# A change to a kernel

A Trainium2 kernel in raw Bass. Each change is traced through the code before it is run; then its result is given, and at the end why.

## The inputs

From the reference program:

~~~python
D_MODEL = 1024
BATCH = 1
SEQ = 256
DEPTH = 2
GRID_W = 64
CTX_LEN = 256
NORM_EPS = 1e-6
ROPE_BASE = 10000.0
NEG_INF = -1e30
A_HEADS = 8
A_KV_HEADS = 2
A_HEAD_DIM = 64
WINDOW = 128
A_BLOCK = 128
B_WIDTH = 512
B_GROUPS = 4
B_CHUNK = 128
C_HEADS = 8
C_Q_LORA = 384
C_KV_LORA = 256
C_NOPE = 64
C_ROPE = 32
C_V = 64
C_BLOCK = 128
D_WIDTH = 512
D_CONV = 3
N_EXPERTS = 16
EXPERT_FF = 1024
EC_FACTOR = 2
A_Q_W = A_HEADS * A_HEAD_DIM
A_KV_W = A_KV_HEADS * A_HEAD_DIM
EVEN_CTX_COLS = 2 * A_KV_W
EVEN_IN = EVEN_CTX_COLS + A_Q_W + 2 * B_WIDTH
EVEN_OUT = A_Q_W + B_WIDTH
ODD_CTX_COLS = C_KV_LORA + C_ROPE
ODD_IN = ODD_CTX_COLS + C_Q_LORA + 3 * D_WIDTH
ODD_OUT = C_HEADS * C_V + D_WIDTH
N_EVEN = (DEPTH + 1) // 2
N_ODD = DEPTH // 2
HEAD_DIM = 64
DIL_GROUPS = ((128, 1), (512, 4), (2048, 16))
HEADS_PER_DIL_GROUP = 4
N_HEADS_A = HEADS_PER_DIL_GROUP * len(DIL_GROUPS)
N_HEADS_B = 6
N_HEADS_C = 6
N_HEADS = N_HEADS_A + N_HEADS_B + N_HEADS_C
ROPE_THETA = 500000.0
def setup_inputs(seed=0):
    out = dict(first_inputs(seed))
    for name, value in second_inputs(seed + 1).items():
        if name != "x":
            out[name + "_2"] = value
    return out
def setup_inputs(seed=0):
    import zlib
    import numpy as np
    out = dict(_drawn_inputs(seed))
    spreads = {}
    factors = {'mod_b': 3.142,
     'norm2_g': 2.799,
     'ev_sink': 8.0,
     'ev_sgu_norm_g': 4.486,
     'od_q_norm_g': 8.0,
     'od_kv_norm_g': 8.0}
    for name, (base, spread) in spreads.items():
        noise = np.random.default_rng([zlib.crc32(name.encode()), seed]).standard_normal(out[name].shape)
        drawn = base * np.exp(spread * noise) if base else spread * noise
        out[name] = jnp.asarray(drawn.astype(out[name].dtype))
    for name, factor in factors.items():
        out[name] = (out[name] * factor).astype(out[name].dtype)
    return out
~~~

## The kernel

This version passes the check below. Parts that the changes do not touch are left out, as marked.

~~~python
from contextlib import ExitStack, contextmanager
import numpy as np
import concourse.bass as bass
from concourse import mybir
F32 = mybir.dt.float32
F32R = mybir.dt.float32r
ALU = mybir.AluOpType
ACT = mybir.ActivationFunctionType
AX = mybir.AxisListType
P = 128
D = 1024
SEQ = 256
TT = SEQ // P
KD = D // P
# ... lines 15 to 17 left out
SLOTS = 6
BANKS = 8
NCOL = CHUNK // KD
# ... lines 21 to 31 left out
Q_LORA, KV_LORA, KR = 384, 256, 32
ZA_W = KV_LORA + KR + Q_LORA
ZB_W = 3 * 512
OD_TAIL = ZA_W + ZB_W - 4 * NCOL
# ... lines 36 to 55 left out
ODZ_ORDER = (1, 2, 3, 4, 0)
# ... lines 57 to 61 left out
    return [(hd, kt) for hd in heads for kt in range(t + 1)]
def ab_keys_per_bank(kind, h, t):
# ... lines 64 to 80 stand in the diff
        del left[:1]
    assert not left
# ... lines 83 to 99 left out
def _tickets():
    n = 0
    def stage(name, keys):
        nonlocal n
        for k in (range(keys) if isinstance(keys, int) else keys):
            TICKET[name, k] = n
            n += 1
# ... lines 107 to 114 left out
    for layer in range(2):
        streams = 2 if layer == 0 else 1
        L = str(layer)
        if layer == 0:
            stage("mod0", range(MOD_EARLY))
            stage("modcol0", [0])
        else:
            stage("modrow1", 4)
# ... lines 123 to 130 stand in the diff
                    stage("modcol0", [1])
                else:
                    stage("modrow0", [x[1] - 1])
# ... lines 134 to 136 left out
            stage("evqk", 1 + EV_PAIRS)
            for what, *x in ev_schedule(ATT_LAGS):
                mixed("evatt", what, x)
# ... lines 140 to 149 stand in the diff
            stage("ukv", [(p, t) for p in range(2) for t in range(4)])
            stage("odkT", OD_HEADS)
            stage("odqT", OD_HEADS // 2)
# ... lines 153 to 184 left out
CHUNK_AT = {}
CHUNK_LAP = {}
def _chunks():
# ... lines 188 to 193 left out
    def repeated(name, first, times):
        nonlocal n
        per = n - first
        assert per % SLOTS == 0, (name, per)
        CHUNK_LAP[name] = per // SLOTS
        n = first + per * times
# ... lines 200 to 207 stand in the diff
    put("mix0", 2)
# ... lines 209 to 223 left out
    for which, j in FF_ORDER:
        CHUNK_AT[which, j] = n
        n += 1
# ... lines 227 to 232 stand in the diff
ATT_CHUNKS = [("qkv", c) for c in range(9)]
# ... lines 234 to 246 left out
PIECES = [(name, k, m) for name, k in ATT_CHUNKS + MLP_CHUNKS for m in range(PIECES_PER_CHUNK)]
# ... lines 248 to 250 left out
def split_order(chunks):
    before = None
    for name, k in chunks:
# ... lines 254 to 259 left out
        before = (name, k)
# ... lines 261 to 275 left out
    return _rope(8, (np.arange(SEQ, dtype=np.float32)[:, None] * inv.astype(np.float32)[None, :]).astype(np.float32))
def shape_constants():
# ... lines 278 to 287 left out
    shift = np.concatenate([(p == q - 1), (p == P - 1) & (q == 0), (p == q + 1), (p == 0) & (q == P - 1)], 1).astype(f)
# ... lines 289 to 298 left out
IDENT, TRI_LE, TRI_GE, ONES, IOTA = 0, 128, 256, 384, 512
# ... lines 300 to 304 left out
HT, XN, BC, MROW, MROW5 = 0, 4096, 11264, 13312, 14848
EV_CAT, EV_Z, EV_CATT = 0, 4096, 4096
# ... lines 307 to 312 stand in the diff
MOE_TMP, MIX_TMP = 6144, 19456
OD_HT, OD_KT, OD_ZA, OD_ZC, OD_CQT, OD_CKVT, OD_ZB, OD_KF, OD_ROPE = 0, 0, 4096, 5440, 6016, 6784, 7808, 7808, 10880
OD_QT, OD_S, OD_PT, OD_SHIFT, OD_CONVW, OD_Q, OD_CAT = 15360, 17408, 18944, 19968, 20480, 20480, 13312
# ... lines 316 to 322 left out
def program(nc, stream, base_c, small_c, ccols, x_in, modb, ev_pack, od_rope, od_pack, b2_masks, b2_rope, gains, out):
    with ExitStack() as ctx:
# ... lines 325 to 327 left out
        def sem(name):
            if name not in sems:
                sems[name] = ctx.enter_context(nc.semaphore(name))
            return sems[name]
# ... lines 332 to 337 left out
        A1, B1, A2, B2 = ([modc[:, layer, n] for layer in range(2)] for n in range(4))
# ... lines 339 to 342 left out
        slot_loaded = [sem(f"slot_loaded{s}") for s in range(SLOTS)]
# ... lines 344 to 346 left out
        def region(off, *shape):
            n = int(np.prod(shape))
            v = arena[:, off:off + n]
            if len(shape) == 2:
                return v.rearrange("p (a b) -> p a b", a=shape[0])
            if len(shape) == 3:
                return v.rearrange("p (a b c) -> p a b c", a=shape[0], b=shape[1])
            return v
        def parts(name, off, *shape):
            return nc.alloc_sbuf_tensor_at(name, [P, *shape], F32R, offset=arena_at + 4 * off)
# ... lines 357 to 363 left out
        def bank(name, key):
            return psum[TICKET[name, key] % BANKS]
        def chunk(name, k):
            return ring[:, CHUNK_AT[name, k] % SLOTS, :]
        def piece_of(name, k, m):
            n = PIECE_AT[name, k, m] % PIECE_BUFS
            if name == "up":
                src, kts, w = chunk(name, k).rearrange("p (k n) -> p k n", k=KD)[:, :, m * P:(m + 1) * P], KD, P
            else:
                kts = 1 if name == "down" else 2
                w = WO_PIECES[k] if name == "wo" else PIECE // kts
                src = chunk(name, k)[:, m * kts * w:(m + 1) * kts * w].rearrange("p (k n) -> p k n", k=kts)
            return src, *(v[:, n, 0:kts * w].rearrange("p (k n) -> p k n", k=kts) for v in (w_hi, w_lo))
        class Banks:
            def __init__(self, eng):
                self.eng, self.lap = eng, 0
            def filled(self, name, key):
                n = TICKET[name, key]
                self.eng.wait_ge(filled_sem[n % BANKS], self.lap + (n // BANKS + 1))
            def drained(self, name, key, back=0):
                n = TICKET[name, key]
                self.eng.wait_ge(drained_sem[n % BANKS], self.lap + (n // BANKS + 1 - back))
            def vacant(self, name, key):
                n = TICKET[name, key]
                if n >= BANKS:
                    self.eng.wait_ge(drained_sem[n % BANKS], self.lap + n // BANKS)
        def frees(name, key):
            return drained_sem[TICKET[name, key] % BANKS]
        def fills(name, key):
            return filled_sem[TICKET[name, key] % BANKS]
        class Steps:
            def __init__(self, eng, semaphore):
                self.eng, self.sem, self.base, self.n = eng, semaphore, 0, 0
            def add(self, ins):
                ins.then_inc(self.sem, 1)
# ... lines 399 to 401 left out
            def do(self, ins):
                self.add(ins)
                self.sync()
            @contextmanager
            def loop(self, times, per):
                before = self.base + self.n
# ... lines 408 to 411 left out
                self.base, self.n = before + times * per, 0
        mrow = region(MROW, 12 * P)
# ... lines 414 to 420 stand in the diff
        ev_s = [region(at, 512) for at in (EV_S, EV_S + 512, EV_S + 1024, EV_SGUW)]
        ev_pt = region(EV_PT, 2, 4, P)
        ev_win = region(EV_WIN, TT, 512)
        ev_sguw = region(EV_SGUW, 4, P)
        ev_sgug = region(EV_SGUG, 512)
# ... lines 426 to 431 left out
        od_za = region(OD_ZA, TT, ZA_W)
        od_zb = region(OD_ZB, TT, ZB_W)
# ... lines 434 to 441 left out
        od_s = [region(at, 512) for at in (OD_S, OD_S + 512, OD_S + 1024, OD_SHIFT)]
        od_pt = region(OD_PT, 2, 4, P)
        od_shift = region(OD_SHIFT, 4, P)
        od_convw = region(OD_CONVW, 3, 512)
        od_cos = region(OD_ROPE, TT, 16)
        od_sin = region(OD_ROPE + TT * 16, TT, 16)
        od_cat = region(OD_CAT, TT, D)
# ... lines 449 to 483 left out
        o_hi, o_lo = parts("hidden_high", B2_OH, KD, SEQ), parts("hidden_low", B2_OL, KD, SEQ)
        w_hi, w_lo = parts("weights_high", B2_WH, PIECE_BUFS, PIECE), parts("weights_low", B2_WL, PIECE_BUFS, PIECE)
        b2_amask = [region(B2_MASK, 384), region(B2_MASK + 384, 768)]
# ... lines 487 to 492 stand in the diff
        lg, lge, lgs = stat[:, 218:282], stat[:, 282:346], stat[:, 346:354]
# ... lines 494 to 498 left out
        ss2, rstd2 = stat[:, 538:544], stat[:, 544:550]
        root4, eps, idle = stat[:, 550:554], stat[:, 554:555], stat[:, 555:583]
        block = ctx.enter_context(nc.Block())
        @block.sync
        def _(sp):
            sp.dma_start(X[:, :, :], x_in).then_inc(sem("x_in"), 16)
            for s in range(SLOTS):
                sp.dma_start(ring[:, s, :], stream[s]).then_inc(slot_loaded[s], 16)
            rounds = N_CHUNKS // SLOTS
            with sp.Fori(1, rounds) as r:
                for s in range(SLOTS):
                    sp.wait_ge(slot_free[s], r)
                    sp.dma_start(ring[:, s, :], stream[bass.ds(r * SLOTS + s, 1)].rearrange("a p n -> (a p) n"))\
                        .then_inc(slot_loaded[s], 16)
            for s in range(N_CHUNKS - rounds * SLOTS):
                sp.wait_ge(slot_free[s], rounds)
                sp.dma_start(ring[:, s, :], stream[rounds * SLOTS + s]).then_inc(slot_loaded[s], 16)
# ... lines 516 to 519 left out
        def _(pool):
            def load(dst, src, name):
                pool.dma_start(dst, src).then_inc(sem(name), 16)
            load(sc[:, :, :], ccols, "c_in")
# ... lines 524 to 533 stand in the diff
            pool.wait_ge(sem("x_mix"), 12)
            load(final_g[0], gains[0], "fg_in")
# ... lines 536 to 541 left out
        def _(pe):
# ... lines 543 to 545 left out
            def mm(o, lhsT, rhs, start, stop, sig=None):
                ins = pe.matmul(o, lhsT, rhs, start=start, stop=stop)
                if sig is not None:
                    ins.then_inc(sig, 1)
                elif owed:
                    ins.then_inc(slot_free[owed.pop(0)], 1)
            def turn(o, in_, n=P, sig=None):
                ins = pe.transpose(o, in_, base[0:n, IDENT:IDENT + n])
                if sig is not None:
                    ins.then_inc(sig, 1)
                elif owed:
                    ins.then_inc(slot_free[owed.pop(0)], 1)
            def arrived(name, k):
                n = CHUNK_AT[name, k]
                pe.wait_ge(slot_loaded[n % SLOTS], state["chunk_lap"] * 16 + 16 * (n // SLOTS + 1))
            def used(name, k):
                owed.append(CHUNK_AT[name, k] % SLOTS)
# ... lines 563 to 565 left out
            def norm(name, xn, tiles, ready, count):
                for t in range(tiles):
                    pe.wait_ge(ready, count - tiles + t + 1)
                    for k in range(KD):
                        if t == 0:
                            b.vacant(name, k)
                        turn(bank(name, k)[:, t * P:(t + 1) * P], xn[:, t, k * P:(k + 1) * P],
                             sig=fills(name, k) if t == tiles - 1 else None)
            def product(name, key, lhs, rhs, kts, width, sig=True, col=0):
# ... lines 575 to 580 stand in the diff
                b.vacant(name, c)
                w = chunk(name, c).rearrange("p (k n) -> p k n", k=KD)
# ... lines 583 to 769 left out
            pe.wait_ge(sem("base_in"), 16)
# ... lines 771 to 791 stand in the diff
                b.vacant("sgu", t)
                for g in range(4):
                    mm(bank("sgu", t)[:, g * P:(g + 1) * P], ev_sguw[:, g, :], ev_z[:, t, 512 + g * P:512 + (g + 1) * P],
                       True, True, fills("sgu", t) if g == 3 else None)
            b.drained("evz", (3, 3))
# ... lines 797 to 826 left out
            for n in range(4):
# ... lines 828 to 835 stand in the diff
                for t in range(TT):
                    for d in range(2):
                        b.vacant("conv", (t, d))
                        o = bank("conv", (t, d))[:, :]
                        seam = t == 1 - d
# ... lines 841 to 858 stand in the diff
                for t in range(4):
                    src = od_za[:, t, :] if t < TT else od_zc[:, t - TT, :]
                    turn(bank("ckvT", j)[:, t * P:(t + 1) * P], src[:, j * P:(j + 1) * P],
# ... lines 862 to 910 left out
            pe.wait_ge(sem("conv_done"), TT)
# ... lines 912 to 1090 left out
        def _(act):
            b = Banks(act)
            squares = [0]
            def copy(o, i, sig=None):
                ins = act.activation(o, i, ACT.Copy)
                if sig is not None:
                    ins.then_inc(sig, 1)
            def root(v, width, sig):
                act.activation(v, v, ACT.Sqrt, bias=eps, scale=1.0 / width).then_inc(sig, 1)
            warm = [0]
            def warm_up(before):
                act.activation(ss[:, 0:1], eps, ACT.Sqrt).then_inc(sem("warm"), 1)
                act.wait_ge(sem("warm"), before + 1)
            def square_sums(x, junk, tiles, ready):
                warm_up(warm[0])
                warm[0] += 1
                for t in range(tiles):
# ... lines 1108 to 1111 left out
                    root(ss[:, t:t + 1], D, sem("root"))
            def norm_out(name, dst, tiles, scale, shift):
                for k in range(0, KD, 2):
                    b.filled(name, k)
                    for s in range(tiles // TT):
                        cols = slice(s * SEQ, (s + 1) * SEQ)
# ... lines 1118 to 1123 stand in the diff
                copy(dst, bank(name, n)[:, :].rearrange("p (q c j) -> p q c j", q=2, c=2), frees(name, n))
            def cat_out(name, dst, width):
# ... lines 1126 to 1134 left out
            def experts(layer):
# ... lines 1136 to 1140 left out
                parts = P // rows
                width, yw = NCOL // parts, D // parts
# ... lines 1143 to 1168 left out
            act.wait_ge(sem("eps"), 1)
            act.wait_ge(sem("c_in"), 16)
# ... lines 1171 to 1178 stand in the diff
                        b.drained("modrow0", 3)
                        act.sem_inc(sem("mod_spread"), 1)
# ... lines 1181 to 1185 left out
                act.activation(ev_z[:, t, c * 512:c * 512 + w], bank("evz", (c, t))[:, 0:w],
                               ACT.Gelu_apprx_tanh if c < 2 else ACT.Copy).then_inc(frees("evz", (c, t)), 1)
                if (c, t) == (2, 3):
                    act.wait_ge(sem("sgu_var"), 4)
                    root(root4, 1, sem("sgu_root"))
# ... lines 1191 to 1193 left out
            for what, *x in ev_schedule(ATT_LAGS_ACT):
# ... lines 1195 to 1200 left out
                if kind == "s":
# ... lines 1202 to 1204 left out
                    act.activation(ls[:, u:u + 1], ev_sink[:, h:h + 1], ACT.Exp, bias=nm[:, u:u + 1]).then_inc(sem("ev_ls"), 1)
# ... lines 1206 to 1212 left out
            square_sums(X, moe_xn, 4, lambda t: act.wait_ge(sem("x_moe"), X_MOE[0] - 4 + t + 1))
# ... lines 1214 to 1228 stand in the diff
                    if c == 0 and t >= TT:
                        copy(od_zc[:, t - TT, :], o[:, 0:KV_LORA + KR], done)
                    elif c == 0:
                        copy(od_za[:, t, 0:512], o[:, :], done)
                    elif c == 1:
                        copy(od_za[:, t, 512:ZA_W], o[:, 0:ZA_W - 512])
                        copy(od_zb[:, t, 0:1024 - ZA_W], o[:, ZA_W - 512:512], done)
                    else:
# ... lines 1237 to 1253 stand in the diff
                    b.filled("uq", (p, t))
                    copy(od_q[:, t, p * 384:(p + 1) * 384], bank("uq", (p, t))[:, 0:384], frees("uq", (p, t)))
# ... lines 1256 to 1280 left out
            with act.Fori(0, B2_LAYERS) as i:
# ... lines 1282 to 1288 left out
                def split_weights(name, k, m):
# ... lines 1290 to 1293 left out
                    if p >= PIECE_BUFS:
                        before = fills_last(*PIECES[p - PIECE_BUFS])
# ... lines 1296 to 1365 left out
                for what, name, k, m in split_order(MLP_CHUNKS):
# ... lines 1367 to 1385 left out
                    elif what == "late" and name == "up":
                        for n in range(2):
                            act.wait_ge(sem("b2_squared"), i * (2 * N_FF) + 2 * k + n + 1)
                            at = k % 2 * 4 + 2 * n
                            copy(o_hi[:, at:at + 2, :], b2_sq[:, n, :].rearrange("p (m q) -> p m q", m=2), sem("hidden_hi"))
# ... lines 1391 to 1403 left out
        def _(dve):
            b = Banks(dve)
            steps = Steps(dve, sem("dve_step"))
            dve.memset(eps, EPS).then_inc(sem("eps"), 1)
            def scaled(x, xn, tiles, n_root):
                for t in range(tiles):
                    dve.wait_ge(sem("root"), n_root - tiles + t + 1)
                    steps.do(dve.reciprocal(rstd[:, t:t + 1], ss[:, t:t + 1]))
                    dve.tensor_scalar(xn[:, t, :], x[:, t, :], rstd[:, t:t + 1], None, ALU.mult).then_inc(sem("xn"), 1)
            def norm_out(name, tiles, dst, scale, shift):
                for k in range(1, KD, 2):
                    b.filled(name, k)
                    for s in range(tiles // TT):
                        cols = slice(s * SEQ, (s + 1) * SEQ)
# ... lines 1418 to 1423 stand in the diff
                    dve.wait_ge(sem("modb_in"), 16 * (layer + 1))
                b.filled(name, c)
                cols = mrow[:, c * P:(c + 1) * P]
                dve.tensor_tensor(cols, bank(name, c)[:, 0:P], cols, ALU.add).then_inc(frees(name, c), 1)
            def mod_cols(layer, half):
                name = f"modcol{layer}"
                b.filled(name, half)
                cols = bank(name, half)[:, :].rearrange("p (v k r) -> p v k r", v=2, k=KD)
                g = gain((G_N1, G_N2)[half] + layer * KD).unsqueeze(2).to_broadcast([P, KD, 2])
                dve.scalar_tensor_tensor(out=modc[:, layer, 2 * half], in0=cols[:, 0, :, 0:2], scalar=1.0, in1=g, op0=ALU.add, op1=ALU.mult)
                dve.tensor_copy(modc[:, layer, 2 * half + 1], cols[:, 1, :, 0:2]).then_inc(frees(name, half), 1)
                b.drained(name, half)
            def rope(x1, x2, cos, sin, tmp, sig):
# ... lines 1437 to 1441 left out
                dve.tensor_tensor(x2, tmp[2], tmp[3], ALU.add).then_inc(sig, 1)
# ... lines 1443 to 1446 left out
            def cat_out(name, dst, width):
                for k in range(1, KD, 2):
                    b.filled(name, k)
                    dve.tensor_copy(dst[:, k, :], bank(name, k)[:, 0:width]).then_inc(frees(name, k), 1)
            def add_gated(name, key, gate, x, tmp, width, sig=None):
# ... lines 1452 to 1454 left out
                ins = dve.tensor_tensor(x, x, tmp[:, 0:width], ALU.add)
# ... lines 1456 to 1459 left out
            def mix(layer):
                L = str(layer)
                streams = 2 - layer
                for t in range(TT * streams):
                    for c in range(2):
                        cols = slice(c * 512, (c + 1) * 512)
                        add_gated("mix" + L, (c, t), bc[:, t // TT, cols], X[:, t, cols], mix_tmp[:, c], 512, sem("x_mix"))
            def experts(layer):
# ... lines 1468 to 1505 left out
                with steps.loop(GROUPS, MOE_STEPS[layer]) as i:
# ... lines 1507 to 1519 left out
                    for k in range(KD):
                        b.filled("gather" + L, k)
                        for s in range(streams):
                            ks = k * streams + s
                            ins = dve.tensor_scalar(moe_x(streams)[:, k, :, s, :], by_expert(bank("gather" + L, k)[:, s * P:(s + 1) * P]),
                                                    scale[:, ks:ks + 1], shift[:, ks:ks + 1], ALU.mult, ALU.add)
                        ins.then_inc(frees("gather" + L, k), 1)
# ... lines 1527 to 1534 left out
                    for n in range(8):
                        t, c = n // pieces, n % pieces
                        cols = slice(c * w, (c + 1) * w)
# ... lines 1538 to 1542 left out
            def weights_out(name, u, dst):
                b.filled(name, u)
                steps.do(dve.reciprocal(rl[:, u[1]:u[1] + 1], l[:, u[1]:u[1] + 1]))
                dve.tensor_scalar(dst, bank(name, u)[:, 0:64], rl[:, u[1]:u[1] + 1], None, ALU.mult).then_inc(frees(name, u), 1)
            scaled(X, xn4, 4, 4)
            for c in range(MOD_EARLY):
# ... lines 1549 to 1555 stand in the diff
                if what == "m":
                    mod_chunk(layer, n)
                elif n == 0:
                    for c in (10, 11):
                        b.drained("mod0", c)
# ... lines 1561 to 1571 stand in the diff
                    var = mv[:, 2 * t + 1:2 * t + 2]
# ... lines 1573 to 1586 stand in the diff
                     heads_tmp(EV_S, 10, 32), sem("ev_rope"))
                dve.wait_ge(sem("ev_rope"), t + 1)
            for t in range(4):
                b.filled("sgu", t)
                for g in range(4):
                    cols = slice(g * P, (g + 1) * P)
# ... lines 1593 to 1598 stand in the diff
                    continue
                kind, u = x
# ... lines 1601 to 1603 left out
                if kind == "s":
# ... lines 1605 to 1607 left out
                    dve.tensor_tensor_reduce(ev_s[u % S_BUFS][:, 0:n], bank("evatt", ("s", u))[:, 0:n], ev_win[:, t % TT, first:512], 1.0, -3e38,
                                             ALU.add, ALU.max, mx[:, u:u + 1]).then_inc(frees("evatt", ("s", u)), 1)
# ... lines 1610 to 1619 left out
            mix(0)
            scaled(X, moe_xn, 4, 8)
# ... lines 1622 to 1648 stand in the diff
                dve.tensor_scalar(part, part, rstd2[:, n:n + 1], None, ALU.mult).then_inc(sem("lora_n"), 1)
            dve.wait_ge(sem("od_in2"), 16)
# ... lines 1651 to 1655 left out
            for j in range(2):
                b.filled("ckvT", j)
                dve.tensor_scalar(od_ckvt[:, j, :], bank("ckvT", j)[:, :], gain(G_KV + j, 1), None, ALU.mult).then_inc(frees("ckvT", j), 1)
            for j in range(3):
                b.filled("cqT", j)
                dve.tensor_scalar(od_cqt[:, j, :], bank("cqT", j)[:, 0:SEQ], gain(G_Q + j, 1), None, ALU.mult).then_inc(frees("cqT", j), 1)
            for t in range(4):
                src = od_za[:, t, KV_LORA:KV_LORA + KR] if t < TT else od_zc[:, t - TT, KV_LORA:]
                kf = od_kf[:, t, :].rearrange("p (h d) -> p h d", h=OD_HEADS)
                dve.tensor_copy(kf[:, :, 64:96], over_heads(src, OD_HEADS, KR)).then_inc(sem("od_kr"), 1)
# ... lines 1666 to 1691 left out
                    dve.wait_ge(sem("root"), n_root - TT + t + 1)
# ... lines 1693 to 1860 left out
        for part in parts:
            stream[at, :, off:off + part.shape[1]] = part
            off += part.shape[1]
    def columns(name, w, width=NCOL, first=0):
# ... lines 1865 to 1875 left out
        at = CHUNK_AT[f"moe{layer}", 0]
# ... lines 1877 to 1900 left out
        at = 0
# ... lines 1902 to 1908 left out
    cols = lambda v: v.reshape(-1, P).T
# ... lines 1910 to 1939 left out
~~~

## The check

Each version is built for the chip and then run in the instruction-level simulator with its race detector on. The run must end, and the outputs must be finite and agree with the reference within bounds. A version can fail by a data race, a semaphore race, a deadlock, NaN or inf, wrong values, a read of memory that it has not written, or a refusal by the build. The simulator fills memory that was never written with NaN and refuses most reads of bytes that still belong to an earlier tile.

## Change 1, to the kernel above

~~~diff
--- before.py
+++ after.py
@@ -64,17 +64,35 @@
     keys = ab_keys(kind, h, t)
     return [keys[i:i + 4] for i in range(0, len(keys), 4)]
 MOD_EARLY = 4
-EVZ_STEPS = [(c, t) for c in range(4) for t in range(4)]
-MOD_IN_EVZ = 8 * [1] + [0, 5] + 2 * [0] + 4 * [1]
+MOD_IN_EVZ = {**{(c, k): 1 for c in range(2) for k in (1, 3, 5, 7)}, **{(2, k): 1 for k in (3, 5, 7)}, (3, 3): 1, (3, 7): 1}
+MOD_IN_EVZ[1, 7] += 5
 EV_MOD = [("m", 0, c) for c in range(MOD_EARLY, 12)] + [("f", 0, n) for n in range(5)] + [("m", 1, c) for c in range(12)]
 def evz_schedule():
     left = list(EV_MOD)
-    for key, n in zip(EVZ_STEPS, MOD_IN_EVZ):
-        yield ("z", *key)
-        yield from left[:n]
-        del left[:n]
+    for c in range(4):
+        for k in range(KD):
+            yield "w", c, k
+            if c and k < 2:
+                yield "z", c - 1, 2 * k
+                yield "z", c - 1, 2 * k + 1
+            n = MOD_IN_EVZ.get((c, k), 0)
+            yield from left[:n]
+            del left[:n]
+    yield from (("z", 3, t) for t in range(4))
+def odz_schedule():
+    before = None
+    for c in ODZ_ORDER:
+        for k in range(KD):
+            yield "w", c, k
+            if before is not None and k == 0:
+                yield from (("z", before, t) for t in range(z_tiles("odz", before)))
+        before = c
+    yield "tail", None, None
+    yield from (("z", before, t) for t in range(z_tiles("odz", before)))
+def z_tiles(name, c):
+    return 4 if name == "evz" or c == 0 else TT
 def ev_schedule(lags):
-    left = EV_MOD[sum(MOD_IN_EVZ):]
+    left = EV_MOD[sum(MOD_IN_EVZ.values()):]
     for step in steps_of(len(EV_UNITS), lags):
         yield from (("a", *x) for x in step)
         yield from left[:1]
@@ -123,8 +141,12 @@
         norm("n1_" + L)
         if layer == 0:
             def mixed(name, what, x):
-                if what in "za":
+                if what == "a":
                     stage(name, [tuple(x)])
+                elif what == "w":
+                    stage(name, [(x[0], t) for t in range(4)] if x[1] == 0 else [])
+                elif what == "z":
+                    pass
                 elif what == "m":
                     stage(f"mod{x[0]}", [x[1]])
                 elif x[1] == 0:
@@ -140,10 +162,8 @@
             stage("modcol1", 2)
         else:
             for c in ODZ_ORDER:
-                for t in range(4 if c == 0 else 2):
-                    if (c, t) == (0, TT):
-                        stage("conv", [(tile, d) for tile in range(TT) for d in range(2)])
-                    stage("odz", [(c, t)])
+                stage("odz", [(c, t) for t in range(z_tiles("odz", c))])
+            stage("conv", [(t, d) for t in range(TT) for d in range(2)])
             stage("ckvT", 2)
             stage("cqT", 3)
             stage("uq", [(p, t) for p in range(2) for t in range(TT)])
@@ -200,8 +220,8 @@
     for c in range(MOD_EARLY):
         CHUNK_AT["mod0", c] = c
     n = MOD_EARLY
-    order = [("evz", x[0]) if what == "z" else (f"mod{x[0]}", x[1])
-             for what, *x in list(evz_schedule()) + EV_MOD[sum(MOD_IN_EVZ):] if what == "m" or what == "z" and x[1] == 0]
+    order = [("evz", x[0]) if what == "w" else (f"mod{x[0]}", x[1])
+             for what, *x in list(evz_schedule()) + EV_MOD[sum(MOD_IN_EVZ.values()):] if what == "m" or what == "w" and x[1] == 0]
     for key in order:
         CHUNK_AT[key] = n
         n += 1
@@ -227,6 +247,12 @@
     repeated("b2", first, B2_LAYERS)
     return n
 N_CHUNKS = _chunks()
+Z_PIECES = [("evz", c, k) for c in range(4) for k in range(KD)] + [("odz", c, k) for c in ODZ_ORDER for k in range(KD)]
+Z_AT = {piece: n for n, piece in enumerate(Z_PIECES)}
+Z_BUFS = 2
+Z_USED_UP_TO = [sum(k < KD - 1 for _, _, k in Z_PIECES[:n + 1]) for n in range(len(Z_PIECES))]
+def z_width(name, c):
+    return (512 if c < 3 else 256) if name == "evz" else 512 if c < 4 else OD_TAIL
 PIECE = 1024
 PIECES_PER_CHUNK = CHUNK // PIECE
 PIECE_BUFS = 3
@@ -307,6 +333,10 @@
 EV_QT, EV_KT, EV_S, EV_PT, EV_PACK = 15360, 17408, 17920, 19456, 20480
 EV_WIN, EV_SGUW, EV_SGUG, EV_SGUB, EV_SINK, EV_ROPE = 20480, 21504, 22016, 22528, 22532, 22540
 EV_PACK_W = 2188
+Z_HI, Z_LO, Z_TOKENS = 0, 15360, 8192
+EV_WEIGHTS = ((19456, 19968), (20480, 20992))
+OD_WEIGHTS = ((13312, 14336), (7040, 19456))
+OD_CONV = 6016
 MOE_XN, MOE_HT, MOE_YST, MOE_OH, MOE_AFF = 0, 4096, 4096, 8192, 10240
 MOE_GW, MOE_XST, MOE_G, MOE_GTR, MOE_GTST = 8704, 17408, 19456, 20480, 21504
 MOE_W = 22016
@@ -414,7 +444,7 @@
         mrow5 = region(MROW5, 2 * P)
         bc = region(BC, 2, D)
         xn4 = region(XN, 4, D)
-        ht4 = region(HT, KD, 512)
+        z_tokens = region(Z_TOKENS, 4, 512)
         ev_z = region(EV_Z, 4, 1792)
         ev_qt = region(EV_QT, EV_PAIRS, 512)
         ev_kt = region(EV_KT, 512)
@@ -487,6 +517,12 @@
         b2_bmask = [region(B2_MASK, P), region(B2_MASK + 1152, 256)]
         b2_cmask = region(B2_MASK + 1408, 384)
         final_g = [region(at, D) for at in FINAL_G]
+        z_hi, z_lo = parts("tokens4_high", Z_HI, KD, 512), parts("tokens4_low", Z_LO, KD, 512)
+        z_weights = {name: [[parts(f"{name}_{part}{n}", at, 512) for part, at in zip(("high", "low"), ats)] for n, ats in enumerate(places)]
+                     for name, places in (("evz", EV_WEIGHTS), ("odz", OD_WEIGHTS))}
+        def z_piece(name, c, k):
+            w = z_width(name, c)
+            return chunk(name, c)[:, k * w:(k + 1) * w], *(v[:, 0:w] for v in z_weights[name][Z_AT[name, c, k] % Z_BUFS])
         mx, nm, ls, l, rl = (stat[:, 34 * n:34 * n + 34] for n in range(5))
         ss, rstd = stat[:, 170:178], stat[:, 178:186]
         bn, mv = stat[:, 186:210], stat[:, 210:218]
@@ -524,10 +560,13 @@
             load(mrow, modb[0], "modb_in")
             load(base[:, :], base_c, "base_in")
             load(small[:, :], small_c, "small_in")
-            load(region(EV_PACK, EV_PACK_W), ev_pack, "ev_in")
+            windows = EV_SGUW - EV_WIN
+            load(region(EV_SGUW, EV_PACK_W - windows), ev_pack[:, windows:], "ev_in")
             pool.wait_ge(sem("mod_saved"), 1)
             pool.wait_ge(sem("mod_spread"), 1)
             load(mrow, modb[1], "modb_in")
+            Banks(pool).filled("evz", (3, 3))
+            load(region(EV_WIN, windows), ev_pack[:, 0:windows], "ev_in2")
             pool.wait_ge(sem("x_moe"), X_MOE[0])
             load(region(OD_SHIFT, 4 * P + 3 * 512), od_pack, "od_in")
             load(region(OD_ROPE, 4 * 16), od_rope, "od_in2")
@@ -575,6 +614,28 @@
                 o = bank(name, key)[:, col:col + width]
                 for n in range(kts):
                     mm(o, lhs(n), rhs(n), n == 0, n == kts - 1, fills(name, key) if sig and n == kts - 1 else None)
+            def z_product(name, c, k):
+                tiles, n = z_tiles(name, c), Z_AT[name, c, k]
+                if k == 0:
+                    for t in range(tiles):
+                        b.vacant(name, (c, t))
+                pe.wait_ge(sem("z_w_lo"), n + 1)
+                if (name, c) in (("evz", 0), ("odz", ODZ_ORDER[0])):
+                    pe.wait_ge(sem("z_tok_lo"), (8 if name == "odz" else 0) + k + 1)
+                _, wh, wl = z_piece(name, c, k)
+                for t in range(tiles):
+                    width = z_width(name, c) if t < TT or name == "evz" else KV_LORA + KR
+                    o = bank(name, (c, t))[:, 0:width]
+                    cols = slice(t * P, (t + 1) * P)
+                    for q, (x, w) in enumerate(((z_hi, wh), (z_hi, wl), (z_lo, wh))):
+                        sig = None
+                        if q == 2 and k == KD - 1:
+                            sig = fills(name, (c, t))
+                        elif q == 2 and t == tiles - 1:
+                            sig = sem("z_used")
+                        mm(o, x[:, k, cols], w[:, 0:width], k == 0 and q == 0, k == KD - 1 and q == 2, sig)
+                if k == KD - 1 and (name, c) != ("odz", 4):
+                    used(name, c)
             def mod_chunk(layer, c):
                 name = f"mod{layer}"
                 arrived(name, c)
@@ -771,21 +832,11 @@
             b.drained("mod0", MOD_EARLY - 1)
             mod_cols(0, 0)
             norm("n1_0", xn4, 4, sem("xn"), 4)
-            for k in (6, 7):
-                b.drained("n1_0", k)
             for what, *x in evz_schedule():
-                if what != "z":
+                if what == "w":
+                    z_product("evz", *x)
+                elif what != "z":
                     modulation(what, *x)
-                    continue
-                c, t = x
-                if t == 0:
-                    arrived("evz", c)
-                width = 512 if c < 3 else 256
-                w = chunk("evz", c)[:, 0:KD * width].rearrange("p (k n) -> p k n", k=KD)
-                b.vacant("evz", (c, t))
-                product("evz", (c, t), lambda k: ht4[:, k, t * P:(t + 1) * P], lambda k: w[:, k, :], KD, width)
-                if t == 3:
-                    used("evz", c)
             pe.wait_ge(sem("ev_in"), 16)
             for t in range(4):
                 pe.wait_ge(sem("sgu_v"), t + 1)
@@ -828,8 +879,6 @@
                 v = 2 + 3 * (n // 2)
                 mod_row("modrow1", n, mrow[:, 2 * v * P:(2 * v + 2) * P], 0)
             norm("n1_1", xn4, 4, sem("xn"), 12)
-            for k in (6, 7):
-                b.drained("n1_1", k)
             def convolution():
                 pe.wait_ge(sem("od_in"), 16)
                 pe.wait_ge(sem("conv_u"), TT)
@@ -841,18 +890,11 @@
                         mm(o, od_shift[:, 2 * d, :], od_zb[:, t, 512:1024], True, not seam, None if seam else fills("conv", (t, d)))
                         if seam:
                             mm(o, od_shift[:, 2 * d + 1, :], od_zb[:, 1 - t, 512:1024], False, True, fills("conv", (t, d)))
-            for c in ODZ_ORDER:
-                arrived("odz", c)
-                width = 512 if c < 4 else OD_TAIL
-                w = chunk("odz", c)[:, 0:KD * width].rearrange("p (k n) -> p k n", k=KD)
-                for t in range(4 if c == 0 else 2):
-                    if (c, t) == (0, TT):
+            for what, c, k in odz_schedule():
+                if what == "w":
+                    z_product("odz", c, k)
+                    if (c, k) == (0, 2):
                         convolution()
-                    n = width if t < TT else KV_LORA + KR
-                    b.vacant("odz", (c, t))
-                    product("odz", (c, t), lambda k: ht4[:, k, t * P:(t + 1) * P], lambda k: w[:, k, 0:n], KD, n)
-                if c < 4:
-                    used("odz", c)
             pe.wait_ge(sem("lora_n"), 6)
             for j in range(2):
                 b.vacant("ckvT", j)
@@ -1118,6 +1160,34 @@
                         ins = act.activation(dst[:, k, cols], bank(name, k)[:, cols], ACT.Identity,
                                              bias=shift[:, k, s:s + 1], scale=scale[:, k, s:s + 1])
                     ins.then_inc(frees(name, k), 1)
+            def norm_split(name, scale, shift, before):
+                for k in range(0, KD + 2, 2):
+                    if k < KD:
+                        b.filled(name, k)
+                        if k >= 4:
+                            act.wait_ge(sem("z_tok_lo"), before + k - 3)
+                        for s in range(2):
+                            cols = slice(s * SEQ, (s + 1) * SEQ)
+                            ins = act.activation(z_tokens[:, k % 4, cols], bank(name, k)[:, cols], ACT.Identity,
+                                                 bias=shift[:, k, s:s + 1], scale=scale[:, k, s:s + 1])
+                        ins.then_inc(frees(name, k), 1)
+                    if k >= 2:
+                        for m in (k - 2, k - 1):
+                            b.drained(name, m)
+                            copy(z_hi[:, m, :], z_tokens[:, m % 4, :], sem("z_tok_hi"))
+            def z_split(name, c, k):
+                n = Z_AT[name, c, k]
+                if k == 0:
+                    at = CHUNK_AT[name, c]
+                    act.wait_ge(slot_loaded[at % SLOTS], 16 * (at // SLOTS + 1))
+                if n >= Z_BUFS and Z_PIECES[n - Z_BUFS][0] == name:
+                    _, c0, k0 = Z_PIECES[n - Z_BUFS]
+                    if k0 == KD - 1:
+                        b.filled(name, (c0, z_tiles(name, c0) - 1))
+                    else:
+                        act.wait_ge(sem("z_used"), Z_USED_UP_TO[n - Z_BUFS])
+                src, high, _ = z_piece(name, c, k)
+                copy(high, src, sem("z_w_hi"))
             def mod_row(name, n):
                 b.filled(name, n)
                 dst = bc[:, n // 2, :].rearrange("p (c q j) -> p q c j", c=2, q=4)[:, 2 * (n % 2):2 * (n % 2) + 2]
@@ -1171,8 +1241,10 @@
             act.activation(sc[:, :, :], sc[:, :, :], ACT.Silu).then_inc(sem("silu_c"), 1)
             square_sums(X, xn4, 4, lambda t: act.wait_ge(sem("x_in"), 16))
             b.drained("modcol0", 0)
-            norm_out("n1_0", ht4, 4, A1[0], B1[0])
+            norm_split("n1_0", A1[0], B1[0], 0)
             for what, *x in evz_schedule():
+                if what == "w":
+                    z_split("evz", *x)
                 if what == "f" and x[1] > 0:
                     mod_row("modrow0", x[1] - 1)
                     if x[1] == 4:
@@ -1214,15 +1286,17 @@
             for n in range(4):
                 mod_row("modrow1", n)
             b.drained("modcol1", 1)
-            norm_out("n1_1", ht4, 4, A1[1], B1[1])
+            norm_split("n1_1", A1[1], B1[1], 8)
             n_sq = [0]
             def lora_squares(parts):
                 for src, col in parts:
                     act.activation(od_s[2][:, 0:src.shape[-1]], src, ACT.Square, accum_out=ss2[:, col:col + 1]).then_inc(sem("lora_sq"), 1)
                     n_sq[0] += 1
                     act.wait_ge(sem("lora_sq"), n_sq[0])
-            for c in ODZ_ORDER:
-                for t in range(4 if c == 0 else 2):
+            for what, c, t in odz_schedule():
+                if what == "w":
+                    z_split("odz", c, t)
+                elif what == "z":
                     b.filled("odz", (c, t))
                     o = bank("odz", (c, t))
                     done = frees("odz", (c, t))
@@ -1237,17 +1311,13 @@
                         at = c * 512 - ZA_W
                         w = 512 if c < 4 else OD_TAIL
                         copy(od_zb[:, t, at:at + w], o[:, 0:w], done)
-                    if (c, t) == (0, TT - 1):
-                        for tile in range(TT):
-                            b.drained("odz", (0, tile))
-                        lora_squares([(od_za[:, tile, 0:KV_LORA], tile) for tile in range(TT)])
-                        lora_squares([(od_za[:, tile, KV_LORA + KR:], 4 + tile) for tile in range(TT)])
-                        root(ss2[:, 0:TT], KV_LORA, sem("lora_root"))
-                        root(ss2[:, 4:6], Q_LORA, sem("lora_root"))
-            for tile in range(TT):
-                b.drained("odz", (0, TT + tile))
+            for tile in range(4):
+                b.drained("odz", (0, tile))
+            lora_squares([(od_za[:, tile, 0:KV_LORA], tile) for tile in range(TT)])
+            lora_squares([(od_za[:, tile, KV_LORA + KR:], 4 + tile) for tile in range(TT)])
             lora_squares([(od_zc[:, tile, 0:KV_LORA], TT + tile) for tile in range(TT)])
-            root(ss2[:, TT:4], KV_LORA, sem("lora_root"))
+            root(ss2[:, 0:4], KV_LORA, sem("lora_root"))
+            root(ss2[:, 4:6], Q_LORA, sem("lora_root"))
             act.wait_ge(sem("conv_done"), TT)
             for p in range(2):
                 for t in range(TT):
@@ -1418,6 +1488,26 @@
                         ins = dve.tensor_scalar(dst[:, k, cols], bank(name, k)[:, cols], scale[:, k, s:s + 1],
                                                 shift[:, k, s:s + 1], ALU.mult, ALU.add)
                     ins.then_inc(frees(name, k), 1)
+            def norm_split(name, scale, shift, before):
+                for k in range(1, KD + 2, 2):
+                    if k < KD:
+                        b.filled(name, k)
+                        if k >= 4:
+                            dve.wait_ge(sem("z_tok_lo"), before + k - 3)
+                        for s in range(2):
+                            cols = slice(s * SEQ, (s + 1) * SEQ)
+                            ins = dve.tensor_scalar(z_tokens[:, k % 4, cols], bank(name, k)[:, cols], scale[:, k, s:s + 1],
+                                                    shift[:, k, s:s + 1], ALU.mult, ALU.add)
+                        ins.then_inc(frees(name, k), 1)
+                    if k > 1:
+                        for m in (k - 3, k - 2):
+                            dve.wait_ge(sem("z_tok_hi"), before + m + 1)
+                            dve.tensor_tensor(z_lo[:, m, :], z_tokens[:, m % 4, :], z_hi[:, m, :].bitcast(F32), ALU.subtract)\
+                                .then_inc(sem("z_tok_lo"), 1)
+            def z_split(name, c, k):
+                dve.wait_ge(sem("z_w_hi"), Z_AT[name, c, k] + 1)
+                src, high, low = z_piece(name, c, k)
+                dve.tensor_tensor(low, src, high.bitcast(F32), ALU.subtract).then_inc(sem("z_w_lo"), 1)
             def mod_chunk(layer, c):
                 name = f"mod{layer}"
                 if c == 0:
@@ -1549,7 +1639,7 @@
                 mod_chunk(0, c)
             dve.wait_ge(sem("small_in"), 16)
             mod_cols(0, 0)
-            norm_out("n1_0", 4, ht4, A1[0], B1[0])
+            norm_split("n1_0", A1[0], B1[0], 0)
             dve.wait_ge(sem("ev_in"), 16)
             steps.add(dve.tensor_scalar(ev_nsink, ev_sink[:, :], -1.0, None, ALU.mult))
             def modulation(what, layer, n):
@@ -1561,11 +1651,21 @@
                     dve.tensor_copy(mrow5, mrow[:, 10 * P:12 * P]).then_inc(sem("mod_saved"), 1)
                     mod_cols(0, 1)
             for what, *x in evz_schedule():
-                if what != "z":
+                if what == "w":
+                    z_split("evz", *x)
+                    c, k = x
+                    if c == 3 and k >= 4:
+                        t = k - 4
+                        if t == 0:
+                            dve.wait_ge(sem("sgu_root"), 1)
+                            steps.do(dve.reciprocal(root4, root4))
+                        v = ev_z[:, t, 512:1024]
+                        steps.do(dve.tensor_scalar(v, v, mv[:, 2 * t:2 * t + 1], root4[:, t:t + 1], ALU.subtract, ALU.mult))
+                        dve.tensor_tensor(v, v, ev_sgug[:, :], ALU.mult).then_inc(sem("sgu_v"), 1)
+                elif what != "z":
                     modulation(what, *x)
-                    continue
-                c, t = x
-                if c == 1:
+                elif x[0] == 1:
+                    t = x[1]
                     b.filled("evz", (1, t))
                     b.drained("evz", (1, t))
                     v = ev_z[:, t, 512:1024]
@@ -1573,14 +1673,7 @@
                     steps.do(dve.bn_stats(bn[:, 6 * t:6 * t + 6], v))
                     steps.do(dve.bn_aggr(mv[:, 2 * t:2 * t + 2], bn[:, 6 * t:6 * t + 6]))
                     dve.tensor_copy(root4[:, t:t + 1], var).then_inc(sem("sgu_var"), 1)
-                elif c == 3:
-                    if t == 0:
-                        dve.wait_ge(sem("sgu_root"), 1)
-                        steps.do(dve.reciprocal(root4, root4))
-                    v = ev_z[:, t, 512:1024]
-                    steps.do(dve.tensor_scalar(v, v, mv[:, 2 * t:2 * t + 1], root4[:, t:t + 1], ALU.subtract, ALU.mult))
-                    dve.tensor_tensor(v, v, ev_sgug[:, :], ALU.mult).then_inc(sem("sgu_v"), 1)
-            b.drained("evz", (3, 1))
+            b.drained("evz", (3, 3))
             for t in range(TT):
                 x = ev_z[:, t, 1152:1792].rearrange("p (h d) -> p h d", d=64)
                 rope(x[:, :, 0:32], x[:, :, 32:64], over_heads(ev_cos[:, t, :], 10, 32), over_heads(ev_sin[:, t, :], 10, 32),
@@ -1593,6 +1686,7 @@
                     ins = dve.scalar_tensor_tensor(out=ev_cat[:, t, 512 + g * P:512 + (g + 1) * P], in0=bank("sgu", t)[:, cols],
                                                    scalar=ev_sgub[:, g:g + 1], in1=ev_z[:, t, cols], op0=ALU.add, op1=ALU.mult)
                 ins.then_inc(frees("sgu", t), 1)
+            dve.wait_ge(sem("ev_in2"), 16)
             for what, *x in ev_schedule(ATT_LAGS):
                 if what != "a":
                     modulation(what, *x)
@@ -1622,27 +1716,39 @@
             norm_out("n2_0", 4, moe_ht, A2[0], B2[0])
             experts(0)
             scaled(X, xn4, 4, 12)
-            norm_out("n1_1", 4, ht4, A1[1], B1[1])
-            b.drained("odz", (4, 1))
-            for t in range(TT):
-                gb, gc, hh = (od_zb[:, t, n * 512:(n + 1) * 512] for n in range(3))
-                dve.tensor_tensor(gc, gc, hh, ALU.mult).then_inc(sem("conv_u"), 1)
-            dve.wait_ge(sem("od_in"), 16)
-            for t in range(TT):
+            norm_split("n1_1", A1[1], B1[1], 8)
+            def convolve(t, part):
                 gb, u = od_zb[:, t, 0:512], od_zb[:, t, 512:1024]
-                acc, tmp = od_s[0], od_s[1]
-                b.filled("conv", (t, 0))
-                dve.tensor_tensor(acc, bank("conv", (t, 0))[:, :], od_convw[:, 0, :], ALU.mult).then_inc(frees("conv", (t, 0)), 1)
-                steps.do(dve.tensor_tensor(tmp, u, od_convw[:, 1, :], ALU.mult))
-                b.drained("conv", (t, 0))
-                steps.do(dve.tensor_tensor(acc, acc, tmp, ALU.add))
-                b.filled("conv", (t, 1))
-                dve.tensor_tensor(tmp, bank("conv", (t, 1))[:, :], od_convw[:, 2, :], ALU.mult).then_inc(frees("conv", (t, 1)), 1)
-                b.drained("conv", (t, 1))
-                steps.do(dve.tensor_tensor(acc, acc, tmp, ALU.add))
-                dve.tensor_tensor(od_cat[:, t, 512:1024], acc, gb, ALU.mult).then_inc(sem("conv_done"), 1)
-                dve.wait_ge(sem("conv_done"), t + 1)
-            dve.wait_ge(sem("lora_root"), 3)
+                acc, tmp = region(OD_CONV, 512), region(OD_CONV + 512, 512)
+                if part == 0:
+                    b.filled("conv", (t, 0))
+                    dve.tensor_tensor(acc, bank("conv", (t, 0))[:, :], od_convw[:, 0, :], ALU.mult).then_inc(frees("conv", (t, 0)), 1)
+                    steps.do(dve.tensor_tensor(tmp, u, od_convw[:, 1, :], ALU.mult))
+                elif part == 1:
+                    b.drained("conv", (t, 0))
+                    steps.do(dve.tensor_tensor(acc, acc, tmp, ALU.add))
+                    b.filled("conv", (t, 1))
+                    dve.tensor_tensor(tmp, bank("conv", (t, 1))[:, :], od_convw[:, 2, :], ALU.mult).then_inc(frees("conv", (t, 1)), 1)
+                else:
+                    b.drained("conv", (t, 1))
+                    steps.do(dve.tensor_tensor(acc, acc, tmp, ALU.add))
+                    dve.tensor_tensor(od_cat[:, t, 512:1024], acc, gb, ALU.mult).then_inc(sem("conv_done"), 1)
+                    dve.wait_ge(sem("conv_done"), t + 1)
+            for what, c, k in odz_schedule():
+                if what == "w":
+                    z_split("odz", c, k)
+                    if c == 0 and k == 0:
+                        dve.wait_ge(sem("od_in"), 16)
+                    elif c == 0 and k == 1:
+                        b.drained("odz", (4, 1))
+                        for t in range(TT):
+                            gb, gc, hh = (od_zb[:, t, n * 512:(n + 1) * 512] for n in range(3))
+                            dve.tensor_tensor(gc, gc, hh, ALU.mult).then_inc(sem("conv_u"), 1)
+                    elif c == 0 and k >= 3:
+                        convolve((k - 3) // 3, (k - 3) % 3)
+                elif what == "tail":
+                    convolve(1, 2)
+            dve.wait_ge(sem("lora_root"), 2)
             steps.do(dve.reciprocal(rstd2[:, :], ss2[:, :]))
             for n in range(6):
                 part = od_za[:, n, 0:KV_LORA] if n < TT else od_zc[:, n - TT, 0:KV_LORA] if n < 4 else od_za[:, n - 4, KV_LORA + KR:]
~~~

### Trace

1. Hunks in order.
- Schedules: `evz_schedule` yields `w` (weight piece) and `z` (tile output) items. `MOD_IN_EVZ` becomes a dict, and `odz_schedule` and `z_tiles` are new.
- `_tickets`: evz takes four tickets at `w` k=0. odz takes its tickets per c, with conv after them.
- `_chunks`: chunk order follows `w`. `Z_PIECES`, `Z_AT`, `Z_BUFS = 2`, `Z_USED_UP_TO` are new.
- Offsets: Z_HI 0, Z_LO 15360, Z_TOKENS 8192, EV_WEIGHTS, OD_WEIGHTS, OD_CONV. Views `z_tokens`, `z_hi`, `z_lo`, `z_weights`.
- Pool: the ev pack is split into `ev_in` and `ev_in2`.
- PE: `z_product` with semaphores `z_w_lo`, `z_tok_lo`, `z_used`. The convolution moves behind piece (0, 2).
- Activation: `norm_split`, `z_split`, lora squares moved to the end. DVE: `norm_split`, `z_split`, sgu steps at c=3, `convolve` in parts.

2. Arena overlap in the even layer. Z_HI is 0..4096, xn4 is 4096..8192, Z_TOKENS is 8192..10240, Z_LO is 15360..19456. Weight buffer 0 is 19456..20480 and buffer 1 is 20480..21504. ev_z is 4096..11264 and covers xn4 and z_tokens. Can the first ev_z write hit live tokens? It waits for `filled("evz", (0, t))`, signalled at k=7, and PE waited there for `z_tok_lo` >= 8, so every token tile has been read. The transposes that read xn4 are earlier PE work. Closed.

3. `norm_split` by hand. Activation writes token slots 0 and 2, waits for `drained(name, 1)` and copies hi 0 and 1. At k=4 it waits for `z_tok_lo` >= 1. DVE reaches lo 0 in its k=3 trip, needing only `z_tok_hi` >= 1. At k=6 Activation wants >= 3. DVE gives lo 2 in its k=5 trip, after `z_tok_hi` >= 3 from Activation's k=4 trip. DVE's k=7 wants >= 4, given in its own k=5 trip. The last trips, k=8 and k=9, finish 6 and 7. No cycle.

4. Weight pieces. Piece n uses buffer n % 2. `act.wait_ge(sem("z_used"), Z_USED_UP_TO[n - Z_BUFS])`: for n=2 the value is 1, signalled by the last tile's q=2 matmul of piece 0. For n=8, piece 6 gives the value 7. For n=9, piece 7 has k0=7 and the wait is `filled("evz", (0, 3))`. DVE writes `low` only after `z_w_hi` >= n+1, which follows that wait. PE reads after `z_w_lo` >= n+1. Matmuls complete in program order (the Trainium skill, "TensorE: Matmul & The Clock Gate"), so the last matmul's signal covers the earlier ones. Closed.

5. Tickets of the even part. Let T be the ticket of evz (0, 0).
- `w` 0,0: evz (0, 0..3) take T..T+3. Mods at k=1,3,5,7 (m 0,4 to m 0,7) take T+4..T+7.
- `w` 1,0: evz (1, 0..3) take T+8..T+11. Mods at k=1,3,5 (m 0,8 to m 0,10) take T+12..T+14.
- (1, 7) has 1 + 5 = 6 entries: m 0,11 takes T+15, f0 (`stage("modcol0", [1])`) takes T+16, f1..f4 (modrow0 0..3) take T+17..T+20.
Each ticket maps to bank ticket % 8, so T+16 shares its bank with T+8, which is evz (1, 0). T+17..T+19 share banks with evz (1, 1..3).

6. First reuse, evz (1, t) over evz (0, t). PE at `w` 1,0 runs `b.vacant` for all four tiles. Activation at that point runs z_split(1, 0), which needs `z_used` 7, then z (0, 0) and z (0, 1). It then runs z_split(1, 1), which needs `filled` of evz (0, 3), already signalled, and then z (0, 2) and z (0, 3). All four banks are freed with nothing more from PE. No deadlock here.

7. Second reuse, f0 over evz (1, 0). Who drains evz (1, 0), and when? The only increment of `frees("evz", ...)` is on Activation's `act.activation(ev_z[:, t, ...], bank("evz", (c, t))...)`, run at the `z` item. In `evz_schedule`, z 1,0 comes from `if c and k < 2: yield "z", c - 1, 2 * k` in trip c=2, k=0. That is after all six entries of (1, 7).
Activation's order is therefore z_split(1, 7), then f1: `mod_row("modrow0", 0)`, f2, f3, f4, then z_split(2, 0), and only then z 1,0. `mod_row` opens with `b.filled(name, n)`, a wait for ticket T+17 to be filled by PE.

8. PE's side. After the (1, 7) piece and m 0,11, PE handles f0. The body of PE's `modulation` is left out. The bank protocol is `vacant`: `wait_ge(drained_sem[n % BANKS], lap + n // BANKS)`. For T+16 that asks for every earlier ticket on the bank to be drained, including T+8. The count is met only by Activation's copy of evz (1, 0). Without such a wait, PE would overwrite a filled and unread bank. Every visible user of a bank on PE calls `b.vacant` first (norm, z_product, sgu, conv, ckvT), so the wait is the reading the code supports.

9. The cycle. PE waits at f0 for evz (1, 0) to be drained. Activation waits at f1 for modrow0 0 to be filled, which PE does only after f0. The copy of evz (1, 0) stands behind that wait on Activation. DVE at f0 passes the drains of mod0 10 and 11, which are its own, and stops in `mod_cols(0, 1)` at `b.filled("modcol0", 1)`, also PE's work. Can anything else raise that drained semaphore? DVE touches evz banks only through `b.filled`/`b.drained` waits. Pool waits for `mod_saved`, which stands behind DVE's f0. Nothing breaks the cycle, and it does not depend on timing. In the old schedule the five f items came after z (2, 1), with each z drained in turn before them, so the old order had no such loop.

10. Does the offset T matter? T+16 and T+8 are congruent modulo 8 for any T. Would fewer mods in between help? Between evz (1, 0) and f0 lie exactly three other evz tickets and four mods, so f0 is the eighth after it. The collision is exact.

11. Remaining places. `ev_in2` is loaded into 20480..21504 after `filled("evz", (3, 3))`, behind the last weight read, and DVE waits for it before ev_win. In the odd part odz takes U..U+11 (2+2+2+2+4) and conv U+12..U+15. Conv reuses the banks of c=3 and c=4, and z 4,t is drained by Activation after z_split(0, 0), which needs only finished pieces. PE reaches the convolution after (0, 2), and DVE gives `conv_u` after its z_split(0, 1). No cycle. `lora_root` now has two increments and DVE waits for 2. These close, but they come later than step 9.

12. Weighing: operand kinds, piece buffers and token slots hold. The fault met first is the bank wait in the middle of layer 0's projection, certain on every schedule: modcol0 1 needs the bank of evz (1, 0), whose drain is queued on Activation behind modrow0 0. The forecast is a deadlock. The one reservation is that PE's `modulation` body is left out.

Verdict before the run: it deadlocks (chance of passing: 5 in 100).

### Result

The version deadlocked.

~~~text
DeadlockException: Deadlock detected!
simulate(): machine quiescent with 46 timeline(s) still parked — deadlock:
  core 0 I-12770: parked on SemWait { wait: SyncWait { sync_type: semaphore, id: 107, ant_name: Some("slot_free1"), wait_mode: sem_ge_reg, wait_value: None, wait_reg: Some("SP_SP___fori_75_i_snap_78") }, receive_overhead_ns: 0 }
  core 0 I-146: parked on SemWait { wait: SyncWait { sync_type: semaphore, id: 137, ant_name: Some("mod_spread"), wait_mode: sem_ge_imm, wait_value: Some(1), wait_reg: None }, receive_overhead_ns: 8 }
  core 0 I-7835: parked on SemWait { wait: SyncWait { sync_type: semaphore, id: 118, ant_name: Some("filled6"), wait_mode: sem_ge_imm, wait_value: Some(4), wait_reg: None }, receive_overhead_ns: 8 }
  core 0 I-839: parked on SemWait { wait: SyncWait { sync_type: semaphore, id: 125, ant_name: Some("drained5"), wait_mode: sem_ge_imm, wait_value: Some(3), wait_reg: None }, receive_overhead_ns: 29 }
[cut]
~~~

## Trying a fix

Step 9 found this cycle. With T=13, PE's `drained5` >= 3 is ticket 29, `modcol0` 1 over `evz` (1, 0); Activation's `filled6` >= 4 is ticket 30, `modrow0` 0. Pool's `mod_spread` follows. The four row products must follow that drain, inside the bank spacing.

~~~diff
--- before.py
+++ after.py
@@ -65,6 +65,6 @@
     return [keys[i:i + 4] for i in range(0, len(keys), 4)]
 MOD_EARLY = 4
-MOD_IN_EVZ = {**{(c, k): 1 for c in range(2) for k in (1, 3, 5, 7)}, **{(2, k): 1 for k in (3, 5, 7)}, (3, 3): 1, (3, 7): 1}
-MOD_IN_EVZ[1, 7] += 5
+MOD_IN_EVZ = {**{(c, k): 1 for c in range(2) for k in (1, 3, 5, 7)}, (2, 1): 4, **{(3, k): 1 for k in (1, 3, 5)}, (3, 7): 2}
+MOD_IN_EVZ[1, 7] += 1
 EV_MOD = [("m", 0, c) for c in range(MOD_EARLY, 12)] + [("f", 0, n) for n in range(5)] + [("m", 1, c) for c in range(12)]
 def evz_schedule():
~~~

Activation skips f0, so it reaches the drain of evz (1, 0). Tickets T+21 to T+24 for f1 to f4 reuse banks of m 0,9 to m 0,11 and f0; evz (3, t) reuses evz (2, t). The last m reuses evz (3, 0), which Activation drains without waiting for it. The total stays 18, so later tickets keep their numbers. Chunk order changes, and later code has not yet run, so a hidden second fault is the main risk. Chance of passing: 77 in 100.

The patched version passed the check.

The run confirms that this cycle is gone and that nothing behind it stopped this check; the patched version was not run on a chip. The patch cures the fault. It gives up placing f1 to f4 before c=2, and any overlap of m 1,0 to m 1,2 with c=2. T=13 and `norm`'s eight tickets rest on left-out lines. By the code, yielding z 1,t ahead of the f items in `evz_schedule` would also break the cycle.

## Why change 1 failed

The rule comes from the code: `vacant` makes PE wait until the earlier tickets on a bank are drained, so an item that Activation waits for may not stand between a fill and a drain that its own filling, or an earlier item on PE, needs.

The original kernel had no such loop because one z item stood for both a tile's product on PE and its copy on Activation. The copies of earlier tiles came before f1; its `[0, 5]` placed the five after (2, 1).

A chip run would hang too (not run): the Trainium skill, "Debugging Trainium Hangs", lists an unsatisfiable set of semaphore waits as a cause.

The trace in hindsight. The forecast before the run was right, and by the real cause. Steps 5, 7 and 9 decided it.

Step 9 is false in one detail: "Pool waits for `mod_saved`, which stands behind DVE's f0". The increment of `mod_saved` precedes `mod_cols(0, 1)` in DVE's f0, so it fires. Pool then waits for `mod_spread`, which Activation raises only after modrow0 3 is drained. The cycle is unchanged.

Step 8 inferred the `vacant` in PE's left-out `modulation`; the wait on a drained semaphore in the message bears it out. The failing run never reached the odd part of step 11. The patched version leaves that part unchanged and passes with it.

To carry over. When a drain is moved later in a schedule that several engines walk, number the bank tickets. Check that no item placed between a fill and its drain needs that same bank while the draining engine, ahead of that drain, waits for this item's fill or a later one.
